# A change to a kernel

A Trainium2 kernel in raw Bass. Each change is traced through the code before it is run; then its result is given, and at the end why.

## The inputs

From the reference program:

~~~python
D_MODEL = 2048
BATCH = 1
SEQ = 256
DEPTH = 1
N_MIXERS = 4
Q_BLOCK = 128
EPS = 1e-6
FOX_HEADS = 16
FOX_HEAD_DIM = D_MODEL // FOX_HEADS
LRU_WIDTH = 2688
LRU_BLOCKS = 16
LRU_BLOCK_DIM = LRU_WIDTH // LRU_BLOCKS
CONV_WIDTH = 4
LRU_C = 8.0
SB_HEADS = 16
SB_HEAD_DIM = D_MODEL // SB_HEADS
MLSTM_HEADS = 4
MLSTM_QK_DIM = D_MODEL // 2 // MLSTM_HEADS
MLSTM_V_DIM = D_MODEL // MLSTM_HEADS
MLSTM_CHUNK = 64
MLSTM_M_INIT = -1e30
D_FF = 4 * D_MODEL
N_ATT_HEADS = 8
HEAD_DIM = 128
ATT_WIDTH = N_ATT_HEADS * HEAD_DIM
MOBA_BLOCK = 256
MOBA_TOPK = 3
Q_CHUNK = 128
N_SGU_GROUPS = 8
SGU_GROUP_DIM = 128
SGU_WIDTH = N_SGU_GROUPS * SGU_GROUP_DIM
SGU_CHUNK = 128
IN_SPLITS = (ATT_WIDTH, ATT_WIDTH, ATT_WIDTH, ATT_WIDTH,
             SGU_WIDTH, SGU_WIDTH, SGU_WIDTH,
             D_MODEL, D_MODEL)
IN_WIDTH = 4 * ATT_WIDTH + 3 * SGU_WIDTH + 2 * D_MODEL
NEG_INF = -1e30
_drawn_inputs = setup_inputs
def setup_inputs(seed=0):
    out = dict(first_inputs(seed))
    for name, value in second_inputs(seed + 1).items():
        if name != "x":
            out[name + "_2"] = value
    return out
def setup_inputs(seed=0):
    import zlib
    import numpy as np
    out = dict(_drawn_inputs(seed))
    spreads = {}
    factors = {'norm_g_2': 8.0,
     'q_norm_g_2': 25.024,
     'k_norm_g_2': 26.042,
     'sgu_norm_g_2': 27.012,
     'b_spatial_2': 4.703}
    for name, (base, spread) in spreads.items():
        noise = np.random.default_rng([zlib.crc32(name.encode()), seed]).standard_normal(out[name].shape)
        drawn = base * np.exp(spread * noise) if base else spread * noise
        out[name] = __import__('jax').numpy.asarray(drawn.astype(out[name].dtype))
    for name, factor in factors.items():
        out[name] = (out[name] * factor).astype(out[name].dtype)
    return out
~~~

## The kernel

This version passes the check below. Parts that the changes do not touch are left out, as marked.

~~~python
from contextlib import ExitStack
import concourse.bass as bass
from concourse import mybir
ALU = mybir.AluOpType
ACT = mybir.ActivationFunctionType
AX = mybir.AxisListType
F32 = mybir.dt.float32
F32R = mybir.dt.float32r
P = 128
TOK = 256
NT = TOK // P
D = 2048
KT = D // P
FOX_HEADS = 16
MOBA_HEADS = 8
FF_GROUPS = 4
CHUNK = 1024
RING = 4
TILE_CHUNKS = 2
GROUP_CHUNKS = 8
GROUP_COLS = 512
EPS = 1e-6
SCALE = float(P) ** -0.5
NEG = -1e30
GELU_CUBE = 0.044715
GELU_SCALE = 0.7978845608028654
CLOCK_STEPS = 22
TURNED_BLOCKS = [(0, 2), (2, 4), (4, 6), (6, 8), (8, 12), (12, 16)]
HALVED_CHUNKS = 2
PHASES = [("fox_v", 32), ("fox_qk", 64), ("fox_out", 32), ("mlp", 256), ("qkv", 64), ("sgu_uz", 48),
          ("gates", 64), ("proj_b", 16), ("proj_a", 16), ("out", 32)]
FIRST = {}
for _name, _n in PHASES:
    FIRST[_name] = sum(n for m, n in PHASES[:len(FIRST)])
N_CHUNKS = sum(n for _, n in PHASES)
HEAD_CHUNKS = 16
HEAD_TILES = 8
TILES_BEFORE = {"fox_qk": 0, "mlp": 32, "sgu_uz": 88, "gates": 112}
GROUPS_BEFORE = {"fox_v": 0, "fox_out": 4, "mlp_head": 8, "mlp": 10, "qkv": 26, "gates": 34, "proj_b": 42,
                 "proj_a": 46, "out": 50}
RES_ADDS = [(0, 0, 256), (0, 256, 512), (0, 512, 1024), (1, 0, 512), (1, 512, 1024), (0, 1024, 1536),
            (1, 1024, 1536), (0, 1536, 2048), (1, 1536, 2048)]
def adds_before(tokens, upto):
    return 1 + max(n for n, (t, _, end) in enumerate(RES_ADDS) if t in tokens and end <= upto)
def norm_step(s):
    return ((0,), s) if s < 4 else ((1,), s - 4) if s < 8 else ((0, 1), s - 4)
def step_count(norm, s):
    return 12 * norm - 4 + s if norm else s
def one(ap, index):
    if isinstance(index, int):
        return ap[:, index, :]
    return ap[:, bass.ds(index, 1), :].rearrange("p a n -> p (a n)")
def build(nc, stream, x, x_turned, fox_w_f, fox_b_f, norm_rows, norm_cols, w_spatial, b_spatial, head_cols, out):
    fox_scratch = nc.dram_tensor("cum_rows", (FOX_HEADS, TOK), F32, kind="Internal").ap()
    with ExitStack() as ctx:
        def sb(name, shape, dt=F32):
            return ctx.enter_context(nc.sbuf_tensor(name, shape, dt))
        def sem(name):
            return ctx.enter_context(nc.semaphore(name))
        raw = sb("raw", [P, RING, CHUNK])
        w_hi = sb("w_hi", [P, RING, CHUNK], F32R)
        w_lo = sb("w_lo", [P, RING, CHUNK], F32R)
        res = sb("res", [P, NT, D])
# ... lines 64 to 140 left out
        bank = [ctx.enter_context(nc.psum_tensor(f"bank{n}", [P, 512], F32)) for n in range(8)]
# ... lines 142 to 148 left out
        def turn_bank(s):
            return bank[(6, 7, 0, 1)[s % 4]]
        def turn_cols(norm, s, k):
            width = P * len(norm_step(s)[0])
            return turn_bank(s)[:, k * width:(k + 1) * width]
        def norm_source(norm, s, k):
            return turn_cols(norm, s, k) if norm else x_feat[:, 2 * s + k, :]
        def norm_gain(norm, kt):
            return cols[:, norm, kt:kt + 1] if norm else first_cols[:, kt:kt + 1]
        def step_tokens(norm, s):
            return slice(0, TOK) if norm == 0 or s >= 8 else slice((s // 4) * P, (s // 4 + 1) * P)
        raw_landed = [sem(f"raw_landed{n}") for n in range(RING)]
        hi_ready = sem("hi_ready")
        lo_ready = sem("lo_ready")
        chunk_done = sem("chunk_done")
        half_group_done = sem("half_group_done")
        tile_taken = [sem("tile_taken0"), sem("tile_taken1")]
        group_taken = [sem("group_taken0"), sem("group_taken1")]
        cols_in = sem("cols_in")
        hcols_in = sem("hcols_in")
        x_feat_in = [sem(f"x_feat_in{n}") for n in range(len(TURNED_BLOCKS))]
        res_in = [sem(f"res_in{n}") for n in range(4)]
        first_landed = [sem(f"first_landed{n}") for n in range(2 * HALVED_CHUNKS)]
        first_x = sem("first_x")
        first_hi = sem("first_hi")
        first_lo = sem("first_lo")
        fox_in = sem("fox_in")
        rowg_in = sem("rowg_in")
        sgu_in = sem("sgu_in")
        w_s_ready = sem("w_s_ready")
        consts_made = sem("consts_made")
        tri_made = sem("tri_made")
        scale_made = sem("scale_made")
        sumsq_ready = sem("sumsq_ready")
        mean_ready = sem("mean_ready")
        var_ready = sem("var_ready")
        rstd_ready = sem("rstd_ready")
        post_var = sem("post_var")
        post_ready = sem("post_ready")
        post_mean = sem("post_mean")
        rstd_sq_ready = sem("rstd_sq_ready")
        diag_ready = sem("diag_ready")
        rows_done = sem("rows_done")
# ... lines 192 to 290 left out
        def _(sp):
            def load(c, slot):
                sp.dma_start(raw[:, slot, :],
                             stream[bass.ds(c, 1), :, :].rearrange("a p n -> p (a n)")
                             if not isinstance(c, int) else stream[c, :, :]).then_inc(raw_landed[slot], 16)
            x_rows = x[0].rearrange("(t p) n -> p t n", p=P)
            def load_res(n):
                block_cols = slice(n * GROUP_COLS, (n + 1) * GROUP_COLS)
                sp.dma_start(res[:, :, block_cols], x_rows[:, :, block_cols]).then_inc(res_in[n], 16)
            def load_turned(n):
                k0, k1 = TURNED_BLOCKS[n]
                here = slice(4096 + k0 * TOK if n else 4080, 4096 + k1 * TOK)
                there = slice(16 + k0 * TOK if n else 0, 16 + k1 * TOK)
                sp.dma_start(gate_flat[:, here], x_turned[:, there]).then_inc(x_feat_in[n], 16)
            def load_half(c, half):
                half_cols = slice(half * GROUP_COLS, (half + 1) * GROUP_COLS)
                sp.dma_start(raw[:, c, half_cols], stream[c, :, half_cols]).then_inc(first_landed[2 * c + half], 16)
            load_turned(0)
            load_half(0, 1)
            load_turned(1)
            load_half(1, 0)
            load_half(1, 1)
            load_turned(2)
            load(2, 2)
            load_turned(3)
            load(3, 3)
            load_turned(4)
            load_turned(5)
            for j in range(1, 3):
                for slot in range(RING):
                    sp.wait_ge(lo_ready, j * RING + (slot + 1 - RING))
                    load(j * RING + slot, slot)
                    if (j, slot) in ((1, 2), (1, 3), (2, 0), (2, 1)):
                        load_res(4 * j + slot - 6)
            with sp.Fori(3, N_CHUNKS // RING) as j:
                for slot in range(RING):
                    sp.wait_ge(lo_ready, j * RING + (slot + 1 - RING))
                    load(j * RING + slot, slot)
            for n in range(4):
                for t in range(NT):
                    sp.wait_ge(out_ready, n * NT + t + 1)
                    cols_n = slice(n * GROUP_COLS, (n + 1) * GROUP_COLS)
                    sp.dma_start(out[0, t * P:(t + 1) * P, cols_n], group_sum[:, t, cols_n]).then_inc(stored, 16)
            sp.wait_ge(stored, 16 * 4 * NT)
        @block.tensor
        def _(pe):
            def feature_tile(c, slot, taken, b):
                pe.wait_ge(tile_taken[b], taken + 1)
                for half in range(TILE_CHUNKS):
                    pe.wait_ge(hi_ready, c + (half + 1))
                    for k in range(8):
                        pe.matmul(tile_sum[b][:, :], w_hi[:, slot + half, k * P:(k + 1) * P],
                                  h_both[:, 8 * half + k, :], start=half == 0 and k == 0, stop=False)
                for half in range(TILE_CHUNKS):
                    pe.wait_ge(lo_ready, c + (half + 1))
                    for k in range(8):
                        mm = pe.matmul(tile_sum[b][:, 0:TOK], w_lo[:, slot + half, k * P:(k + 1) * P],
                                       h_both[:, 8 * half + k, 0:TOK], start=False, stop=half == 1 and k == 7)
                    mm.then_inc(chunk_done, 1)
            def group_chunk(c, slot, j, dst, x_hi, x_lo, chunks=GROUP_CHUNKS, k0=0):
                pe.wait_ge(lo_ready, c + 1)
                last = j == chunks - 1
# ... lines 353 to 355 left out
                for k, t in steps:
                    w = slice(k * GROUP_COLS, (k + 1) * GROUP_COLS)
                    tt = slice(t * P, (t + 1) * P)
                    parts = ((x_hi, w_hi), (x_lo, w_hi), (x_hi, w_lo))
                    for n, (xt, wt) in enumerate(parts):
                        mm = pe.matmul(dst[t][:, :], xt[:, k0 + 2 * j + k, tt], wt[:, slot, w],
                                       start=j == 0 and k == 0 and n == 0, stop=last and k == 1 and n == 2)
                    if last and k == 1 and t == 0:
                        mm.then_inc(half_group_done, 1)
                mm.then_inc(chunk_done, 1)
            def half_chunk(c, slot, j, dst, x_hi, x_lo, t, between={}):
                pe.wait_ge(lo_ready, c + 1)
                tt = slice(t * P, (t + 1) * P)
                for k in range(2):
                    if k in between:
                        between[k]()
                    w = slice(k * GROUP_COLS, (k + 1) * GROUP_COLS)
                    parts = ((x_hi, w_hi), (x_lo, w_hi), (x_hi, w_lo))
                    for n, (xt, wt) in enumerate(parts):
                        mm = pe.matmul(dst[t][:, :], xt[:, 2 * j + k, tt], wt[:, slot, w],
                                       start=j == 0 and k == 0 and n == 0,
                                       stop=j == GROUP_CHUNKS - 1 and k == 1 and n == 2)
                if t == 1:
                    mm.then_inc(chunk_done, 1)
                elif j == GROUP_CHUNKS - 1:
                    mm.then_inc(half_group_done, 1)
            def group(c, g, taken, x_hi, x_lo, before={}, after={}):
                pe.wait_ge(group_taken[g], taken + 1)
                for j in range(GROUP_CHUNKS):
                    if j in before:
                        before[j]()
                    group_chunk(c + j, j % RING, j, group_bank[g], x_hi, x_lo)
                    if j in after:
                        after[j]()
            def group_pair(c, taken, x_hi, x_lo, before={}, after={}):
                group(c, 0, taken, x_hi, x_lo, before, after)
                group(c + GROUP_CHUNKS, 1, taken, x_hi, x_lo)
            def keep_clock(n):
                for _ in range(n):
                    pe.transpose(tile_sum[1][:, 0:P], ident[:, :], ident[:, :])
            def opening_chunk(j):
                def products(k, xt, wt, first=False):
                    w = slice(k * GROUP_COLS, (k + 1) * GROUP_COLS)
                    for t in range(NT):
                        mm = pe.matmul(group_bank[0][t][:, :], xt[:, 2 * j + k, t * P:(t + 1) * P], wt[:, j, w],
                                       start=first, stop=False)
                    return mm
                if j < HALVED_CHUNKS:
                    for k in range(2):
                        pe.wait_ge(xt_hi, 2 * j + k + 1)
                        pe.wait_ge(first_hi, 2 * j + k + 1)
                        products(k, h_hi, w_hi, j == 0 and k == 0)
                        if j == 0 and k == 0:
                            pe.wait_ge(first_x, 1)
                        else:
                            pe.wait_ge(h_ready, j + 1)
                        products(k, h_lo, w_hi)
                        pe.wait_ge(first_lo, 2 * j + k + 1)
                        mm = products(k, h_hi, w_lo)
                else:
                    pe.wait_ge(hi_ready, j + 1)
                    pe.wait_ge(h_ready, j + 1)
                    for k in range(2):
                        products(k, h_hi, w_hi)
                        products(k, h_lo, w_hi)
                    pe.wait_ge(lo_ready, j + 1)
                    for k in range(2):
                        mm = products(k, h_hi, w_lo)
                mm.then_inc(chunk_done, 1)
            def opening_groups():
                pe.wait_ge(group_taken[0], 1)
                keep_clock(CLOCK_STEPS)
                for j in range(4):
                    opening_chunk(j)
                for j in range(4, 8):
                    pe.wait_ge(h_ready, j + 1)
                    group_chunk(j, j % RING, j, group_bank[0], h_hi, h_lo)
                group(GROUP_CHUNKS, 1, 0, h_hi, h_lo)
            def turn_step(norm, s):
                tokens, j = norm_step(s)
                pe.wait_ge(res_added, len(RES_ADDS) * (norm - 1) + adds_before(tokens, 512 * (j // 2 + 1) if s else 256))
                if s >= 4:
                    pe.wait_ge(h_ready, step_count(norm, s - 4) + 1)
                for k in range(2):
                    for n, t in enumerate(tokens):
                        f0 = j * 256 + k * P
                        mm = pe.transpose(turn_cols(norm, s, k)[:, n * P:(n + 1) * P], res[:, t, f0:f0 + P],
                                          ident[:, :])
                mm.then_inc(xt_done, 1)
            def last_group(c, taken, norm, x_hi, x_lo, before={}):
# ... lines 446 to 454 left out
                for j in range(4, 8):
                    half_chunk(c + j, j - 4, j, group_bank[1], x_hi, x_lo, 1,
                               {1: lambda: turn_step(norm, 0)} if j == 7 else {})
                turn_step(norm, 1)
            def first_groups(c, taken, norm):
                def h_in(s):
                    pe.wait_ge(h_ready, step_count(norm, s) + 1)
# ... lines 462 to 477 left out
            def scores(n):
                pe.wait_ge(q_ready, n + 1)
                pe.wait_ge(k_ready, n + 1)
                pe.matmul(score[:, 0:P], q_head[:, 0:P], k_head[:, 0:P], start=True, stop=True)
                pe.matmul(score[:, P:384], q_head[:, P:TOK], k_head[:, :], start=True,
                          stop=True).then_inc(s_done, 1)
            def turn_probs(n):
                pe.wait_ge(prob_ready, 2 * n + 2)
                for b in range(3):
                    mm = pe.transpose(turned[:, b * P:(b + 1) * P], prob[:, b * P:(b + 1) * P], ident[:, :])
                mm.then_inc(t_done, 1)
            def weigh_values(n):
                pe.wait_ge(probT_ready, n + 1)
                pe.wait_ge(v_head_ready, n + 1)
                if not isinstance(n, int) or n >= 1:
                    pe.wait_ge(att_ready, n)
                pe.matmul(pv_sum[:, 0:TOK], v_head[:, 0, :], probT[:, 0:TOK], start=True, stop=False)
                pe.matmul(pv_sum[:, P:TOK], v_head[:, 1, :], probT[:, TOK:384], start=False,
                          stop=True).then_inc(pv_done, 1)
# ... lines 497 to 502 left out
            def rows_of_rstd(norm):
                pe.wait_ge(diag_ready, norm)
                for t in range(NT):
                    mm = pe.matmul(score[:, t * P:(t + 1) * P], ones[:, :], rstd_diag[:, t, :],
                                   start=True, stop=True)
                mm.then_inc(rows_done, 1)
            def turn_gates():
                pe.wait_ge(f_rows_ready, 2)
                for t in range(NT):
                    mm = pe.matmul(turned[:, 256 + 16 * t:272 + 16 * t], f_rows[:, t * P:(t + 1) * P], f_fold,
                                   start=True, stop=True)
                mm.then_inc(f_turned, 1)
# ... lines 515 to 524 left out
            def fox_head(h, heads_before):
                c = FIRST["fox_qk"] + h * 4
                feature_tile(c, 0, h, 0)
                if heads_before >= 2:
                    turn_probs(h - 2)
                if heads_before >= 1:
                    scores(h - 1)
                feature_tile(c + 2, 2, h, 1)
                if heads_before >= 2:
                    weigh_values(h - 2)
# ... lines 535 to 538 left out
            def heads_in(j):
                return lambda: pe.wait_ge(att_ready, 2 * j + 2)
            def tail(*steps):
                def run():
                    for step, n in steps:
                        step(n)
                return run
# ... lines 546 to 550 left out
            def turn_head(g):
                pe.wait_ge(head_squared, 2 * g + 2)
                if g == 1:
                    pe.wait_ge(head_ready, 4)
                for b in range(2):
                    for q in range(2):
                        for t in range(NT):
                            f0 = g * GROUP_COLS + (2 * b + q) * P
                            mm = pe.transpose(bank[6 + b][:, q * TOK + t * P:q * TOK + (t + 1) * P],
                                              head_h[:, t, f0:f0 + P], ident[:, :])
                    mm.then_inc(head_turned, 1)
            def mlp_tiles(g, i):
                c = FIRST["mlp"] + g * 64
                for b in range(2):
                    feature_tile(c + (i * 4 + 2 * b), 2 * b, g * 8 + (i + 12), b)
                    if isinstance(i, int) and b == 0:
                        turn_head(i - 4)
            def hidden_in(g, j):
                if isinstance(g, int) and g == 0:
                    return lambda: (pe.wait_ge(head_ready, 2 * j + 2) if j < 4 else pe.wait_ge(ff_ready, 2 * j - 6))
                return lambda: pe.wait_ge(ff_ready, g * 16 + (2 * j - 6))
            def hidden_of(g):
                return {j: hidden_in(g, j) for j in range(8)}
# ... lines 574 to 639 left out
            def turn_merged(n):
                pe.wait_ge(merged_f, 2 * n + 2)
                if n >= 1:
                    pe.wait_ge(merged_ready, 4 * n)
                for b in range(2):
                    for q in range(2):
                        for t in range(NT):
                            f0 = (2 * b + q) * P
                            mm = pe.transpose(bank[6 + b][:, q * TOK + t * P:q * TOK + (t + 1) * P],
                                              merged[n % 2][:, t, f0:f0 + P], ident[:, :])
                    mm.then_inc(merged_turned, 1)
            def project(name, n, taken, k0, after={}):
                pe.wait_ge(gate_taken[n % 2], taken)
                for j in range(4):
                    group_chunk(FIRST[name] + 4 * n + j, j, j, gate_bank[n % 2], a_hi, a_lo, 4, k0)
                    if j in after:
                        after[j]()
            pe.wait_ge(sgu_ready, 8)
            for n in range(4):
                project("proj_b", n, 5 + n // 2, 8,
                        {1: lambda: weigh_values(FOX_HEADS + MOBA_HEADS - 1)} if n == 0 else {})
            pe.wait_ge(att_ready, FOX_HEADS + MOBA_HEADS)
            for n in range(4):
                project("proj_a", n, 7 + n // 2, 0, {2: lambda m=n - 1: turn_merged(m)} if n else {})
            def merged_in(j):
                return lambda: pe.wait_ge(merged_ready, 2 * j + 2)
            pe.wait_ge(gate_taken[0], 9)
            group_pair(FIRST["out"], 17, h_hi, h_lo, before={j: merged_in(j) for j in range(8)},
                       after={2: lambda: turn_merged(3)})
            group_pair(FIRST["out"] + 16, 18, h_hi, h_lo)
        @block.scalar
        def _(act):
            def split(c, slot, lap):
                act.wait_ge(chunk_done, c + 1)
                act.wait_ge(raw_landed[slot], lap * 16 + 16)
                nc.scalar.activation(w_hi[:, slot, :], raw[:, slot, :], ACT.Copy).then_inc(hi_ready, 1)
            def splits(c, lap, slots):
                for s in slots:
                    split(c + s, s, lap)
            def norm_block(norm, s):
                if norm:
                    act.wait_ge(xt_done, 12 * (norm - 1) + s + 1)
                else:
                    act.wait_ge(x_feat_in[min(s, s // 2 + 2)], 16)
                for k in range(2):
                    norm_half(norm, s, k)
            def norm_half(norm, s, k):
                kt = 2 * (norm_step(s)[1] if norm else s) + k
                nc.scalar.activation(h_hi[:, kt, step_tokens(norm, s)], norm_source(norm, s, k), ACT.Copy,
                                     scale=norm_gain(norm, kt)).then_inc(xt_hi, 1)
            def exps(n):
                act.wait_ge(max_ready, n * 2 + 2)
                nc.scalar.activation(prob[:, 0:P], logit[:, 0:P], ACT.Exp, bias=neg_max[:, 0:1],
                                     accum_out=row_sum[:, 0:1]).then_inc(exp_ready, 1)
                nc.scalar.activation(prob[:, P:384], logit[:, P:384], ACT.Exp, bias=neg_max[:, 1:2],
                                     accum_out=row_sum[:, 1:2]).then_inc(exp_ready, 1)
            def keep_probT(n):
                act.wait_ge(t_done, n + 1)
                nc.scalar.activation(probT[:, :], turned[:, 0:384], ACT.Copy).then_inc(probT_ready, 1)
            def fox_att_hi(n):
                act.wait_ge(pv_done, n + 1)
                nc.scalar.activation(one(a_hi, n), pv_sum[:, 0:TOK], ACT.Copy).then_inc(att_hi, 1)
            act.dma_start(raw[:, 0, 0:GROUP_COLS], stream[0, :, 0:GROUP_COLS]).then_inc(first_landed[0], 16)
            act.wait_ge(consts_made, 1)
            nc.scalar.activation(sq_all[:, 0:1], half_neg[:, 0:1], ACT.Copy)
            act.dma_start(cols[:, :, :], norm_cols).then_inc(cols_in, 16)
            act.dma_start(hcols[:, :], head_cols).then_inc(hcols_in, 16)
            def res_square(norm, n):
                b, t = n // 2, n % 2
                if norm > 0:
                    act.wait_ge(res_added, len(RES_ADDS) * (norm - 1) + adds_before((t,), 512 * (b + 1)))
                else:
                    act.wait_ge(res_in[b], 16)
                if n > 0:
                    act.wait_ge(sumsq_ready, 8 * norm + n)
                nc.scalar.activation(junk, res[:, t, b * GROUP_COLS:(b + 1) * GROUP_COLS], ACT.Square,
                                     accum_out=sq_sum[:, t, b:b + 1]).then_inc(sumsq_ready, 1)
            def first_split(s):
                act.wait_ge(raw_landed[s], 16)
                nc.scalar.activation(w_hi[:, s, :], raw[:, s, :], ACT.Copy).then_inc(hi_ready, 1)
            def first_half(c, half):
                half_cols = slice(half * GROUP_COLS, (half + 1) * GROUP_COLS)
                act.wait_ge(first_landed[2 * c + half], 16)
                nc.scalar.activation(w_hi[:, c, half_cols], raw[:, c, half_cols], ACT.Copy).then_inc(first_hi, 1)
            def halves_split(c):
                act.sem_inc(raw_landed[c], 16)
                act.wait_ge(first_hi, 2 * c + 2)
                act.sem_inc(hi_ready, 1)
            c = FIRST["fox_v"]
            act.wait_ge(x_feat_in[0], 16)
            norm_half(0, 0, 0)
            first_half(0, 0)
            norm_half(0, 0, 1)
            first_half(0, 1)
            halves_split(0)
            norm_block(0, 1)
            for half in range(2):
                first_half(1, half)
            halves_split(1)
            norm_block(0, 2)
            first_split(2)
            norm_block(0, 3)
            first_split(3)
            act.dma_start(w_f, fox_w_f).then_inc(fox_in, 16)
            for t in range(NT):
                act.dma_start(b_f[:, t, :], fox_b_f.broadcast_to([P, FOX_HEADS])).then_inc(fox_in, 16)
            for j in range(17):
                if j + 4 < 8:
                    norm_block(0, j + 4)
                split(c + j, j % RING, 1 + j // RING)
# ... lines 750 to 781 left out
            def group_squares(c, g, n, sums, done):
                act.wait_ge(half_group_done, GROUPS_BEFORE["fox_out"] + n + 1)
                for t in range(NT):
                    if t == 1:
                        act.wait_ge(chunk_done, c + GROUP_CHUNKS)
                    if t == 1:
                        act.wait_ge(done, 2 * n + 1)
                    elif n >= 1:
                        act.wait_ge(done, 2 * n)
                    nc.scalar.activation(junk, group_bank[g][t][:, :], ACT.Square,
                                         accum_out=sums[:, t, n:n + 1]).then_inc(done, 1)
            def next_split(k):
                split(k, k % RING, k // RING + 1)
            c = FIRST["fox_out"]
            for n in range(4):
                for j in range(8 if n < 3 else 4):
                    k = 8 * n + j
                    if j == 7:
                        group_squares(c + 8 * n, n % 2, n, sq_sum, group_sq)
                    next_split(c + k)
                    if n == 0 and j == 1:
                        keep_probT(14)
                    if n == 0 and j == 2:
                        exps(15)
                    if n == 0 and j == 3:
                        fox_att_hi(14)
                    if n == 0 and j == 4:
                        keep_probT(15)
                    if n == 0 and j == 5:
                        fox_att_hi(15)
            def boundary(norm, e, square):
# ... lines 813 to 824 left out
            def fox_square(t):
                if t == 0:
                    act.wait_ge(half_group_done, GROUPS_BEFORE["fox_out"] + 4)
                else:
                    act.wait_ge(chunk_done, FIRST["fox_out"] + 32)
                act.wait_ge(group_sq, 6 + t)
                nc.scalar.activation(junk, group_bank[1][t][:, :], ACT.Square,
                                     accum_out=sq_sum[:, t, 3:4]).then_inc(group_sq, 1)
# ... lines 833 to 838 left out
            def keep_head(g):
                for t in range(NT):
                    nc.scalar.activation(head_h[:, t, g * GROUP_COLS:(g + 1) * GROUP_COLS], group_bank[g][t][:, :],
                                         ACT.Relu).then_inc(head_relu, 1)
                act.wait_ge(head_relu, 2 * g + 2)
                act.sem_inc(group_taken[g], 1)
                for t in range(NT):
                    half = head_h[:, t, g * GROUP_COLS:(g + 1) * GROUP_COLS]
                    nc.scalar.activation(half, half, ACT.Square).then_inc(head_squared, 1)
            def head_to_hi(g):
                for b in range(2):
                    act.wait_ge(head_turned, 2 * g + b + 1)
                    for q in range(2):
                        nc.scalar.activation(a_hi[:, 4 * g + 2 * b + q, :], bank[6 + b][:, q * TOK:(q + 1) * TOK],
                                             ACT.Copy).then_inc(head_hi, 1)
# ... lines 854 to 861 left out
            def mlp_tiles(g, i):
                c = FIRST["mlp"] + g * 64
                lap = g * 16 + (FIRST["mlp"] // RING + 1)
                for b in range(2):
                    tile = g * 16 + (i * 2 + (b - HEAD_TILES))
                    c_b = c + (i * 4 + 2 * b)
                    split(c_b, 2 * b, lap + i)
                    act.wait_ge(relu2_ready, tile + 1)
                    nc.scalar.activation(one(a_hi, i * 2 + b), relu2[b], ACT.Copy).then_inc(ff_hi, 1)
                    split(c_b + 1, 2 * b + 1, lap + i)
                    if isinstance(i, int) and b == 0:
                        head_to_hi(i - 4)
            def mlp_group(g, start, last):
# ... lines 875 to 890 left out
            def ff_square(n, t):
                act.wait_ge(ff_sum_ready, 24 + 2 * n + t + 1)
                if 2 * n + t > 0:
                    act.wait_ge(ff_sq, 2 * n + t)
                nc.scalar.activation(junk, group_sum[:, t, n * GROUP_COLS:(n + 1) * GROUP_COLS],
                                     ACT.Square, accum_out=sq_sum[:, t, n:n + 1]).then_inc(ff_sq, 1)
            mlp_tiles(0, 4)
# ... lines 898 to 911 left out
            for n in range(2):
                act.wait_ge(rstd_ready, 3)
                for t in range(NT):
                    m = 2 * n + t
                    cols_n = slice(n * GROUP_COLS, (n + 1) * GROUP_COLS)
                    nc.scalar.activation(vb[:, t, cols_n], group_bank[n][t][:, :], ACT.Copy,
                                         scale=rstd[:, t:t + 1]).then_inc(vb_x, 1)
# ... lines 919 to 933 left out
                for t in range(NT):
                    m = 2 * n + t
                    act.wait_ge(vb_gelu, m + 1)
                    nc.scalar.activation(gelu_a[:, t, :], vb[:, t, n * GROUP_COLS:(n + 1) * GROUP_COLS],
                                         ACT.Square).then_inc(vb_sq2, 1)
                if n == 0:
# ... lines 940 to 952 left out
            def uz_chunks(base, i, b):
                return (FIRST["sgu_uz"] + base * 16 + (i * 4 + 2 * b),
                        i + (FIRST["sgu_uz"] // RING + base * 4 + 1))
# ... lines 956 to 984 left out
            def moba_att_hi(n):
                act.wait_ge(att_f_ready, n - 15)
                nc.scalar.activation(one(a_hi, n - FOX_HEADS), att_f[:, :], ACT.Copy).then_inc(att_hi, 1)
            def gate_head(h, b, first):
# ... lines 989 to 1002 left out
                for t in range(NT):
                    nc.scalar.activation(gate[:, t, bass.ds(h * GROUP_COLS, GROUP_COLS)], gate_bank[b][t][:, :],
                                         ACT.Tanh, scale=half_rstd[:, t:t + 1]).then_inc(gate_ready, 1)
                act.wait_ge(gate_ready, h * 2 + 2)
# ... lines 1007 to 1015 left out
            def merged_to_hi(n):
                for b in range(2):
                    act.wait_ge(merged_turned, 2 * n + b + 1)
                    for q in range(2):
                        nc.scalar.activation(h_hi[:, 4 * n + 2 * b + q, :], bank[6 + b][:, q * TOK:(q + 1) * TOK],
                                             ACT.Copy, scale=0.5).then_inc(merged_hi, 1)
# ... lines 1022 to 1027 left out
            for k in range(16):
                next_split(c + k)
                if k >= 4 and k % 4 == 2:
                    merged_to_hi(k // 4 - 1)
            c = FIRST["out"]
# ... lines 1033 to 1037 left out
        def _(dve):
            def rest(c, slot):
                dve.wait_ge(hi_ready, c + (RING + 1))
                nc.vector.tensor_tensor(w_lo[:, slot, :], raw[:, slot, :], w_hi[:, slot, :].bitcast(F32),
                                        ALU.subtract).then_inc(lo_ready, 1)
            def rests(c, slots):
                for s in slots:
                    rest(c + s, s)
            def norm_block(norm, s):
                dve.wait_ge(xt_hi, 2 * step_count(norm, s) + 2)
                for k in range(2):
                    ins = norm_half(norm, s, k)
                ins.then_inc(h_ready, 1)
            def norm_half(norm, s, k):
                kt = 2 * (norm_step(s)[1] if norm else s) + k
                tt = step_tokens(norm, s)
                return nc.vector.scalar_tensor_tensor(
                    out=h_lo[:, kt, tt], in0=norm_source(norm, s, k), scalar=norm_gain(norm, kt),
                    in1=h_hi[:, kt, tt].bitcast(F32), op0=ALU.mult, op1=ALU.subtract)
            def soften(n, add):
                dve.wait_ge(s_done, n + 1)
                nc.vector.tensor_tensor(logit[:, :], score[:, 0:384], add[:, :], ALU.add).then_inc(logit_ready, 1)
                dve.wait_ge(logit_ready, n + 1)
                nc.vector.tensor_reduce(neg_max[:, 0:1], logit[:, 0:P], AX.X, ALU.max,
                                        negate=True).then_inc(max_ready, 1)
                nc.vector.tensor_reduce(neg_max[:, 1:2], logit[:, P:384], AX.X, ALU.max,
                                        negate=True).then_inc(max_ready, 1)
            def normalise(n):
                dve.wait_ge(exp_ready, n * 2 + 2)
                nc.vector.reciprocal(row_inv[:, :], row_sum[:, :]).then_inc(inv_ready, 1)
                dve.wait_ge(inv_ready, n + 1)
                nc.vector.tensor_scalar(prob[:, 0:P], prob[:, 0:P], row_inv[:, 0:1], None,
                                        ALU.mult).then_inc(prob_ready, 1)
                nc.vector.tensor_scalar(prob[:, P:384], prob[:, P:384], row_inv[:, 1:2], None,
                                        ALU.mult).then_inc(prob_ready, 1)
            def fox_att_lo(n):
                dve.wait_ge(att_hi, n + 1)
                nc.vector.tensor_tensor(one(a_lo, n), pv_sum[:, 0:TOK], one(a_hi, n).bitcast(F32),
                                        ALU.subtract).then_inc(att_ready, 1)
            def add_halves(dst, bank_rows):
                return nc.vector.tensor_reduce(dst, bank_rows[:, :].rearrange("p (s t) -> p t s", s=2), AX.X,
                                               ALU.add)
            for s in (*tile_taken, *group_taken, *gate_taken):
                dve.sem_inc(s, 1)
            def first_rest(s):
                dve.wait_ge(hi_ready, s + 1)
                nc.vector.tensor_tensor(w_lo[:, s, :], raw[:, s, :], w_hi[:, s, :].bitcast(F32),
                                        ALU.subtract).then_inc(lo_ready, 1)
            def scale_of_rows(norm):
                dve.wait_ge(sumsq_ready, 8 * norm + 8)
                nc.vector.tensor_reduce(sq_all[:, :], sq_sum[:, :, :], AX.X, ALU.add).then_inc(mean_ready, 1)
            def diagonal(norm):
                dve.wait_ge(rstd_ready, norm)
                for t in range(NT):
                    ins = nc.vector.tensor_scalar(rstd_diag[:, t, :], ident[:, :], rstd[:, t:t + 1], None, ALU.mult)
                ins.then_inc(diag_ready, 1 if norm == 1 else 2)
            def keep_rows(n):
                dve.wait_ge(rows_done, n)
                nc.vector.tensor_copy(rstd_rows[:, :], score[:, 0:TOK]).then_inc(rows_ready, 1)
            def keep_v(n):
                g = n % 2
                dve.wait_ge(chunk_done, FIRST["fox_v"] + 8 * (n + 1))
                cols_n = slice(n * GROUP_COLS, (n + 1) * GROUP_COLS)
                for t in range(NT):
                    nc.vector.tensor_scalar(fox_v[:, t, cols_n], group_bank[g][t][:, :], rstd[:, t:t + 1], None,
                                            ALU.mult).then_inc(v_ready, 1)
                dve.wait_ge(v_ready, 2 * n + 2)
                dve.sem_inc(group_taken[g], 1)
            def first_half(c, half):
                half_cols = slice(half * GROUP_COLS, (half + 1) * GROUP_COLS)
                dve.wait_ge(first_hi, 2 * c + half + 1)
                nc.vector.tensor_tensor(w_lo[:, c, half_cols], raw[:, c, half_cols],
                                        w_hi[:, c, half_cols].bitcast(F32), ALU.subtract).then_inc(first_lo, 1)
            def halves_split(c):
                dve.wait_ge(first_lo, 2 * c + 2)
                dve.sem_inc(lo_ready, 1)
            c = FIRST["fox_v"]
            dve.wait_ge(xt_hi, 1)
            norm_half(0, 0, 0).then_inc(first_x, 1)
            first_half(0, 0)
            dve.wait_ge(xt_hi, 2)
            norm_half(0, 0, 1).then_inc(h_ready, 1)
            first_half(0, 1)
            halves_split(0)
            norm_block(0, 1)
            for half in range(2):
                first_half(1, half)
            halves_split(1)
            norm_block(0, 2)
            first_rest(2)
            norm_block(0, 3)
            first_rest(3)
            for j in range(12):
                if j + 4 < 8:
                    norm_block(0, j + 4)
                rest(c + j, j % RING)
# ... lines 1134 to 1156 left out
            nc.vector.scalar_tensor_tensor(out=f_abs, in0=f_z, scalar=-1.0, in1=f_z, op0=ALU.mult,
                                           op1=ALU.min).then_inc(f_step, 1)
            nc.vector.tensor_scalar(f_min, f_z, 0.0, None, ALU.min).then_inc(f_step, 1)
            dve.wait_ge(f_exp_ready, 2)
            dve.wait_ge(f_step, 2)
# ... lines 1162 to 1203 left out
            def total_squares(t):
                nc.vector.tensor_reduce(sq_all[:, t:t + 1], sq_sum[:, t, :], AX.X, ALU.add).then_inc(post_mean, 1)
            def next_rest(k):
                rest(k, k % RING)
            def add_res(norm, n):
                t, start, end = RES_ADDS[n]
                cols_n = slice(start, end)
                if n == 0 or n == 3:
                    dve.wait_ge(post_ready, 2 * norm + t - 1)
                if n == 7:
                    dve.wait_ge(group_gained, 8 * norm)
                nc.vector.scalar_tensor_tensor(out=res[:, t, cols_n], in0=group_sum[:, t, cols_n],
                                               scalar=post_rstd[:, t:t + 1], in1=res[:, t, cols_n],
                                               op0=ALU.mult, op1=ALU.add).then_inc(res_added, 1)
# ... lines 1218 to 1247 left out
            def fox_gain(n, t):
                cols_n = slice(n * GROUP_COLS, (n + 1) * GROUP_COLS)
                dve.wait_ge(group_sq, 2 * n + t + 1)
                nc.vector.tensor_tensor(group_sum[:, t, cols_n], group_bank[n % 2][t][:, :],
                                        rowg[:, cols_n], ALU.mult).then_inc(group_gained, 1)
                if t == 1:
                    dve.wait_ge(group_gained, 2 * n + 2)
                    dve.sem_inc(group_taken[n % 2], 1)
            c = FIRST["fox_out"]
            for n in range(4):
                for j in range(8 if n < 3 else 4):
                    if j == 7:
                        dve.wait_ge(rowg_in, 16)
                        for t in range(NT):
                            fox_gain(n, t)
                    next_rest(c + 8 * n + j)
                    if n == 0 and j == 1:
                        dve.wait_ge(bias_ready, 16)
                        soften(15, bias)
                    if n == 0 and j == 2:
                        normalise(15)
                    if n == 0 and j == 3:
                        fox_att_lo(14)
                    if n == 0 and j == 5:
                        fox_att_lo(15)
            def fox_total(t):
                dve.wait_ge(group_sq, 7 + t)
                total_squares(t)
# ... lines 1276 to 1279 left out
            def mlp_tiles(g, i):
                c = FIRST["mlp"] + g * 64
                for b in range(2):
# ... lines 1283 to 1295 left out
                    rest(c_b + 1, 2 * b + 1)
                    if isinstance(i, int) and b == 0:
                        head_to_lo(i - 4)
            def head_to_lo(g):
                for b in range(2):
                    dve.wait_ge(head_hi, 4 * g + 2 * b + 2)
                    for q in range(2):
                        kt = 4 * g + 2 * b + q
                        nc.vector.tensor_tensor(a_lo[:, kt, :], bank[6 + b][:, q * TOK:(q + 1) * TOK],
                                                a_hi[:, kt, :].bitcast(F32), ALU.subtract).then_inc(head_ready, 1)
# ... lines 1306 to 1332 left out
            def add_half(g, n, b, t):
                c = FIRST["mlp"] + g * 64
                if t == 0:
                    dve.wait_ge(half_group_done, g * 4 + (n + (GROUPS_BEFORE["mlp"] + 1)))
                else:
                    dve.wait_ge(chunk_done, c + (n * 8 + 40))
                dst = group_sum[:, t, bass.ds(n * GROUP_COLS, GROUP_COLS)]
                nc.vector.scalar_tensor_tensor(out=dst, in0=group_bank[b][t][:, :],
                                               scalar=rstd_sq[:, t:t + 1], in1=dst, op0=ALU.mult,
                                               op1=ALU.add).then_inc(ff_sum_ready, 1)
            def add_group(g, n, b):
                for t in range(NT):
                    add_half(g, n, b, t)
                dve.wait_ge(ff_sum_ready, g * 8 + (n * 2 + 2))
                dve.sem_inc(group_taken[b], 1)
            def ff_gain(n, t):
                cols_n = slice(n * GROUP_COLS, (n + 1) * GROUP_COLS)
                dve.wait_ge(ff_sq, 2 * n + t + 1)
                nc.vector.tensor_tensor(group_sum[:, t, cols_n], group_sum[:, t, cols_n],
                                        rowg[:, cols_n], ALU.mult).then_inc(group_gained, 1)
            def ff_drain(t):
                add_half(FF_GROUPS - 1, 3, 1, t)
                if t == 1:
                    dve.wait_ge(ff_sum_ready, 8 * FF_GROUPS)
                    dve.sem_inc(group_taken[1], 1)
            def ff_total(t):
                dve.wait_ge(ff_sq, 7 + t)
                total_squares(t)
# ... lines 1361 to 1424 left out
            def scale_tile(b, c, g):
                dve.wait_ge(chunk_done, c + 2)
                add_halves(uz_x[b], tile_sum[b]).then_inc(uz_summed, 1)
                dve.wait_ge(uz_summed, g + 1)
                dve.sem_inc(tile_taken[b], 1)
                nc.vector.tensor_tensor(uz_x[b], uz_x[b], rstd_rows[:, :], ALU.mult).then_inc(uz_scaled, 1)
                dve.wait_ge(uz_scaled, g + 1)
# ... lines 1432 to 1482 left out
            def moba_gated(n):
                dve.wait_ge(pv_done, n + 1)
                nc.vector.scalar_tensor_tensor(out=att_f[:, :], in0=pv_sum[:, 0:TOK], scalar=0.5,
                                               in1=one(za_silu, n - FOX_HEADS), op0=ALU.mult,
                                               op1=ALU.mult).then_inc(att_f_ready, 1)
            def moba_att_lo(n):
                dve.wait_ge(att_hi, n + 1)
                dve.wait_ge(att_f_ready, n - 15)
                nc.vector.tensor_tensor(one(a_lo, n - FOX_HEADS), att_f[:, :],
                                        one(a_hi, n - FOX_HEADS).bitcast(F32),
                                        ALU.subtract).then_inc(att_ready, 1)
# ... lines 1494 to 1532 left out
            def merged_to_lo(n):
                for b in range(2):
                    dve.wait_ge(merged_hi, 4 * n + 2 * b + 2)
                    for q in range(2):
                        kt = 4 * n + 2 * b + q
                        nc.vector.scalar_tensor_tensor(out=h_lo[:, kt, :], in0=bank[6 + b][:, q * TOK:(q + 1) * TOK],
                                                       scalar=0.5, in1=h_hi[:, kt, :].bitcast(F32), op0=ALU.mult,
                                                       op1=ALU.subtract).then_inc(merged_ready, 1)
# ... lines 1541 to 1584 left out
            def pow_norm(dst, n, var, ready):
                nc.gpsimd.tensor_scalar(mean_sq[:, :], sq_all[:, :], 1.0 / D, EPS, ALU.mult,
                                        ALU.add).then_inc(var, 1)
                pool.wait_ge(var, n)
                nc.gpsimd.tensor_tensor(dst[:, :], mean_sq[:, :], half_neg[:, 0:2], ALU.pow).then_inc(ready, 1)
# ... lines 1590 to 1633 left out
            def pow_post(n):
                t = n % 2
                pool.wait_ge(post_mean, n + 1)
                nc.gpsimd.tensor_scalar(mean_sq[:, t:t + 1], sq_all[:, t:t + 1], 1.0 / D, EPS, ALU.mult,
                                        ALU.add).then_inc(post_var, 1)
                pool.wait_ge(post_var, n + 1)
                nc.gpsimd.tensor_tensor(post_rstd[:, t:t + 1], mean_sq[:, t:t + 1], half_neg[:, t:t + 1],
                                        ALU.pow).then_inc(post_ready, 1)
# ... lines 1642 to 1665 left out
            def rows_by_head(dst, src, r, h):
                for t in range(NT):
                    s = src[:, t, bass.ds(h * P, P)]
                    c = r[:, t, bass.ds(h, 1)].broadcast_to([P, P])
                    ins = nc.gpsimd.tensor_tensor(dst[:, t, :], s, c, ALU.mult)
                return ins
# ... lines 1672 to 1686 left out
            def stage_moba(h, first):
                if not first:
                    pool.wait_ge(qk_turned, h)
                rows_by_head(qk_norm[:, 0:2, :], qkv, head_rstd, h).then_inc(qk_norm_ready, 1)
                rows_by_head(qk_norm[:, 2:4, :], qkv, head_rstd, h + 8).then_inc(qk_norm_ready, 1)
                if first:
                    pool.wait_ge(mixed_ready, 16)
                else:
                    pool.wait_ge(pv_done, h + FOX_HEADS)
                nc.gpsimd.tensor_copy(v_head[:, :, :],
                                      qkv[:, :, bass.ds(h * P + 2048, P)]).then_inc(v_head_ready, 1)
# ... lines 1698 to 1700 left out
def feature_tiles(w):
    k, f = w.shape
    return w.reshape(k // 1024, 8, P, f // P, P).transpose(3, 0, 2, 1, 4).reshape(-1, P, CHUNK)
def token_groups(w):
    k, f = w.shape
    return w.reshape(k // 256, 2, P, f // GROUP_COLS, GROUP_COLS).transpose(3, 0, 2, 1, 4).reshape(-1, P, CHUNK)
def paired_groups(w):
    groups = token_groups(w).reshape(2, 2, GROUP_CHUNKS // 2, P, CHUNK)
    return groups.transpose(1, 0, 2, 3, 4).reshape(-1, P, CHUNK)
def kernel(**inputs):
# ... lines 1711 to 1750 left out
    aps = [nc.dram_tensor(f"in_{name}", v.shape, mybir.dt.from_np(v.dtype), kind="ExternalInput").ap()
           for name, v in arrays.items()]
    out = nc.dram_tensor("out", (1, TOK, D), F32, kind="ExternalOutput").ap()
# ... lines 1754 to 1757 left out
~~~

## The check

Each version is built for the chip and then run in the instruction-level simulator with its race detector on. The run must end, and the outputs must be finite and agree with the reference within bounds. A version can fail by a data race, a semaphore race, a deadlock, NaN or inf, wrong values, a read of memory that it has not written, or a refusal by the build. The simulator fills memory that was never written with NaN and refuses most reads of bytes that still belong to an earlier tile.

## Change 1, to the kernel above

~~~diff
--- before.py
+++ after.py
@@ -25,7 +25,7 @@
 GELU_CUBE = 0.044715
 GELU_SCALE = 0.7978845608028654
 CLOCK_STEPS = 22
-TURNED_BLOCKS = [(0, 2), (2, 4), (4, 6), (6, 8), (8, 12), (12, 16)]
+TURNED_BLOCKS = [(0, 1), (1, 2), (2, 4), (4, 6), (6, 8), (8, 10), (10, 12), (12, 16)]
 HALVED_CHUNKS = 2
 PHASES = [("fox_v", 32), ("fox_qk", 64), ("fox_out", 32), ("mlp", 256), ("qkv", 64), ("sgu_uz", 48),
           ("gates", 64), ("proj_b", 16), ("proj_a", 16), ("out", 32)]
@@ -306,20 +306,22 @@
                 half_cols = slice(half * GROUP_COLS, (half + 1) * GROUP_COLS)
                 sp.dma_start(raw[:, c, half_cols], stream[c, :, half_cols]).then_inc(first_landed[2 * c + half], 16)
             load_turned(0)
+            load_turned(1)
             load_half(0, 1)
-            load_turned(1)
+            load_turned(2)
             load_half(1, 0)
             load_half(1, 1)
-            load_turned(2)
+            load_turned(3)
             load(2, 2)
-            load_turned(3)
+            load_turned(4)
             load(3, 3)
-            load_turned(4)
             load_turned(5)
             for j in range(1, 3):
                 for slot in range(RING):
                     sp.wait_ge(lo_ready, j * RING + (slot + 1 - RING))
                     load(j * RING + slot, slot)
+                    if (j, slot) in ((1, 0), (1, 1)):
+                        load_turned(6 + slot)
                     if (j, slot) in ((1, 2), (1, 3), (2, 0), (2, 1)):
                         load_res(4 * j + slot - 6)
             with sp.Fori(3, N_CHUNKS // RING) as j:
@@ -680,7 +682,7 @@
                 if norm:
                     act.wait_ge(xt_done, 12 * (norm - 1) + s + 1)
                 else:
-                    act.wait_ge(x_feat_in[min(s, s // 2 + 2)], 16)
+                    act.wait_ge(x_feat_in[min(s + 1, 7)], 16)
                 for k in range(2):
                     norm_half(norm, s, k)
             def norm_half(norm, s, k):
@@ -728,7 +730,7 @@
             c = FIRST["fox_v"]
             act.wait_ge(x_feat_in[0], 16)
             norm_half(0, 0, 0)
-            first_half(0, 0)
+            act.wait_ge(x_feat_in[1], 16)
             norm_half(0, 0, 1)
             first_half(0, 1)
             halves_split(0)
@@ -1112,6 +1114,8 @@
                 dve.wait_ge(first_lo, 2 * c + 2)
                 dve.sem_inc(lo_ready, 1)
             c = FIRST["fox_v"]
+            dve.wait_ge(first_landed[0], 16)
+            nc.vector.tensor_copy(w_hi[:, 0, 0:GROUP_COLS], raw[:, 0, 0:GROUP_COLS]).then_inc(first_hi, 1)
             dve.wait_ge(xt_hi, 1)
             norm_half(0, 0, 0).then_inc(first_x, 1)
             first_half(0, 0)
~~~

### Trace

1. The hunks in order.
   - `TURNED_BLOCKS` goes from six entries to eight, and `x_feat_in` grows with it.
   - SP: `load_turned` is re-indexed. Blocks 6 and 7 move into the `j == 1` trips at slots 0 and 1, into `gate_flat`.
   - ACT `norm_block`: the wait index becomes `min(s + 1, 7)`.
   - ACT opening: `first_half(0, 0)` is removed and a wait on `x_feat_in[1]` takes its place.
   - DVE opening: adds a wait on `first_landed[0]` and a `tensor_copy` of `raw` slot 0, columns 0:512, into `w_hi`, incrementing `first_hi`.

2. Do the blocks still cover all 16 k tiles? The ranges 0-1, 1-2, 2-4, 4-6, 6-8, 8-10, 10-12 and 12-16 are contiguous. For n=0, `here` is 4080:4352 and `there` is 0:272, equal widths with the 16 leading columns kept. For n=1, `here` is 4352:4608 and `there` is 272:528. Coverage holds.

3. Does each `norm_block` wait name the block it reads? s=1 reads kt 2,3 and waits on index 2, block (2,4). s=2 uses 3, s=3 uses 4, s=4 uses 5 (8,10), s=5 uses 6 (10,12). s=6 and s=7 use 7 (12,16). `norm_half(0, 0, 0)` reads kt 0 after `x_feat_in[0]`; `norm_half(0, 0, 1)` reads kt 1 after the added `act.wait_ge(x_feat_in[1], 16)`. DVE reads the same columns after `xt_hi` 1 and 2, so it is covered through ACT.

4. Can the delayed loads form a cycle? At j=1, slot 0, SP waits for `lo_ready` >= 4+1-4 = 1, then issues chunk 4 and block 6. At slot 1 it waits for 2 and issues block 7. `lo_ready` 1 and 2 come from `halves_split(0)` and `halves_split(1)` on DVE, which need `xt_hi` up to 4 and blocks 0 to 2 only. ACT needs block 6 at `norm_block(0, 5)`, after chunk 0's next split, whose `chunk_done` 1 needs only blocks 0 and 1. No cycle arises. A later load at slot 2 or in the loop is unaffected.

5. Is the new operand legal? `tensor_copy` reads F32 SBUF and writes F32R SBUF on VectorE, the same output dtype as the subtraction into `w_lo`. Both are whole 4-byte elements in one partition range. DVE's wait for the ACT-issued DMA of `first_landed[0]` uses the full 16.

6. Who now increments `first_hi`? Before, ACT alone did so, in order (0,0), (0,1), (1,0), (1,1). Now DVE supplies (0,0) and ACT the other three. ACT's path to (0,1) is `x_feat_in[0]`, `norm_half(0, 0, 0)`, `x_feat_in[1]`, `norm_half(0, 0, 1)`, then `act.wait_ge(first_landed[2 * c + half], 16)` with index 1. Nothing there waits for DVE's copy, and DVE's copy waits only for `first_landed[0]`. The two increments are unordered.

7. Which waits can then take the wrong one? PE in `opening_chunk(0)`, k=0, has `pe.wait_ge(first_hi, 2 * j + k + 1)`, value 1, then multiplies `w_hi[:, 0, 0:512]`. If `first_landed[0]` is late, ACT's half (0,1) brings the value to 1 while columns 0:512 are unwritten. `pe.wait_ge(xt_hi, 1)` comes from ACT and says nothing of the copy. DVE's `first_half(0, 0)` also waits for 1 before reading `w_hi` columns 0:512; its own copy may still be in flight when ACT's increment satisfies it. The Trainium skill's Vector engine page warns that DRAIN does not make a same-engine read after write safe.

8. Could another wait order them? PE's earlier wait in `opening_groups` is `group_taken[0]` >= 1, raised by DVE's initial `dve.sem_inc`, which precedes the copy, and `keep_clock` adds no wait. `first_x` is waited only after the first products. So value 1 stays ambiguous at both places.

9. Are the higher values sound? DVE `first_half(0, 1)` and ACT `halves_split(0)` wait for 2. ACT cannot reach (1,0) before `act.wait_ge(first_hi, 2 * c + 2)`, so 2 needs both increments. Values 3 and 4 then come from ACT in order. The reuse of `raw` slot 0 at chunk 4 follows `lo_ready` 1, which follows `first_lo` 2 and hence the DVE reads. Those places close.

10. The deciding code is printed; the parts left out of `last_group`, `fox_head` and others are not at issue. Block indices, coverage and progress hold. The fault is threshold 1 of `first_hi`, met by either of two unordered increments, from ACT and from DVE. A stale or unwritten read of `w_hi` is its consequence on some schedules, while the ambiguous wait exists on every schedule. The forecast is a semaphore race, with a data race on `w_hi` as the nearer alternative report.

Verdict before the run: it fails with a semaphore race (chance of passing: 6 in 100).

### Result

The version failed with a semaphore race.

~~~text
SemaphoreRace: Activation (I-5506) increments semaphore 131:first_hi from 1 to 2 and is not ordered after DVE (I-7404)'s wait for it >= 1, which can be met by DVE (I-7400) (incremented it to 1) and also by this update: on hardware the wait may pass after either.
~~~

## Trying a fix

Steps 6 to 8 found it. DVE (I-7400) is the copy; Activation (I-5506) raising `first_hi` from 1 to 2 is ACT's `first_half(0, 1)`; the wait is DVE (I-7404)'s. The repair tried here orders ACT's increment after DVE's; one ACT wait serves PE's wait too.

~~~diff
--- before.py
+++ after.py
@@ -733,4 +733,5 @@
             act.wait_ge(x_feat_in[1], 16)
             norm_half(0, 0, 1)
+            act.wait_ge(first_hi, 1)
             first_half(0, 1)
             halves_split(0)
~~~

Only DVE's copy can now satisfy the first threshold, and ACT's increment follows it, so both waits for 1 prove that columns 0:512 are written. Totals stay 2 and 4. No cycle arises: the copy needs only `first_landed[0]`, whose DMA ACT issues earlier. The remaining risk is a hidden fault in left-out users of `gate_flat`, which the later blocks 6 and 7 might disturb, or the copy's F32R output. Chance of passing: 87 in 100.

The patched version passed the check.

The pass confirms that ordering ACT's half behind DVE's copy ends the reported race without deadlock or a second fault that the check finds; the patched version was not run on a chip. The patch cures the fault. It gives up the overlap of that copy with ACT's conversion of columns 512:1024; a semaphore for the copy alone would keep it.

## Why change 1 failed

The message rests on this rule: a wait for at least a count must not be satisfiable by another update that is ordered neither after the wait nor after the increments that the wait counted. In the earlier kernel ACT alone raised `first_hi`, in queue order, so each count named one half.

A chip could be harmed too. If ACT's half finishes first, PE can multiply columns 0:512 before they are written. DVE's wait likewise does not prove that its own copy has landed, but `norm_half(0, 0, 0)` stands between the copy and the subtraction, and the Trainium skill reports that one intervening DVE op removed the stale read it measured. Wrong values on a chip: not run.

The trace in hindsight. The forecast before the first run was right, and steps 6 and 7 decided it. Of the two waits that step 7 lists, the message reports the one on DVE; PE's is not reported. The alternative in step 10, a data race on `w_hi`, is a consequence of the same wait, and the patched version does not have it, since both readers of that half wait for a count that the copy reaches first. The pass also agrees with steps 2 to 5 on block coverage, wait indices, progress and the copy's dtypes, as far as the simulator goes. Step 8's list of PE's earlier waits rests on left-out lines, since the call of `opening_groups` is not printed; the reported DVE wait does not depend on it.

To carry over. When one of several increments of a counting semaphore moves to another engine, check every threshold on it: a count names a particular producer only while it cannot be satisfied by another update that is ordered neither after the wait nor after the increments that it counts.
